# A change to a kernel

A Trainium2 kernel in raw Bass. Each change is traced through the code before it is run; then its result is given, and at the end why.

## The inputs

From the reference program:

~~~python
D_MODEL = 1024
BATCH = 1
SEQ = 512
DEPTH = 2
GRID_W = 64
CTX_LEN = 256
EXPAND = 2
D_INNER = EXPAND * D_MODEL
HG_HEAD_DIM = 128
HG_HEADS = D_INNER // HG_HEAD_DIM
HG_STREAMS = 5
FT_GROUPS = 8
FT_GROUP_DIM = D_INNER // FT_GROUPS
CHUNK = 64
N_MIXERS = 2
N_HGRN = (DEPTH + 1) // 2
N_FOURIER = DEPTH // 2
EPS = 1e-6
DEPTH_2 = 1
N_META = 16
D_RNN = 1024
N_RNN_HEADS = 4
RNN_HEAD_DIM = D_RNN // N_RNN_HEADS
RNN_CONV_WIDTH = 4
RG_LRU_C = 8.0
D_CONV = 1024
CONV_WIDTH = 31
D_FF = 2816
FFN_RESIDUAL_WEIGHT = 0.5
IN_SIZES = (D_RNN, D_RNN, D_CONV, D_CONV, D_MODEL, D_MODEL)
IN_TOTAL = sum(IN_SIZES)
IN_SPLITS = tuple(int(v) for v in np.cumsum(IN_SIZES)[:-1])
_drawn_inputs = setup_inputs
def setup_inputs(seed=0):
    out = dict(first_inputs(seed))
    for name, value in second_inputs(seed + 1).items():
        if name != "x":
            out[name + "_2"] = value
    return out
def setup_inputs(seed=0):
    import zlib
    import numpy as np
    out = dict(_drawn_inputs(seed))
    spreads = {}
    factors = {'ctx': 7.924,
     'c_ctx': 8.0,
     'ada_b': 4.779,
     'norm_g': 3.14,
     'hg_lb_logits': 6.511,
     'hg_norm_g': 4.358,
     'ffn1_norm_2': 6.461,
     'mix_norm_2': 6.388,
     'b_in_2': 9.824,
     'rnn_conv_b_2': 12.127,
     'rg_b_a_2': 61.123,
     'rg_b_x_2': 49.451,
     'conv_dw_b_2': 64.0,
     'conv_ln_g_2': 61.368,
     'conv_ln_b_2': 200.0,
     'conv_b_proj_2': 200.0,
     'ffn2_norm_2': 21.987,
     'final_norm_2': 21.067}
    for name, (base, spread) in spreads.items():
        noise = np.random.default_rng([zlib.crc32(name.encode()), seed]).standard_normal(out[name].shape)
        drawn = base * np.exp(spread * noise) if base else spread * noise
        out[name] = __import__('jax').numpy.asarray(drawn.astype(out[name].dtype))
    for name, factor in factors.items():
        out[name] = (out[name] * factor).astype(out[name].dtype)
    return out
~~~

## The kernel

This version passes the check below. Parts that the changes do not touch are left out, as marked.

~~~python
from contextlib import ExitStack
import numpy as np
import concourse.bass as bass
from concourse import mybir
F32 = mybir.dt.float32
F32R = mybir.dt.float32r
I32 = mybir.dt.int32
ALU = mybir.AluOpType
ACT = mybir.ActivationFunctionType
ds = bass.ds
P = 128
D = 1024
KD = D // P
E = 2048
HEADS = E // P
T = 512
TT = T // P
TC = 256
CT = TC // P
TA = TC + T
AT = TA // P
GROUPS = 8
META = 16
TM = META + T
HALF = TM // 2
DFF = 2816
FT = DFF // P
FF_GROUPS = (8, 8, 6)
DW = 31
RW = 4
EARLY = 4
Z_BANK = 2
EPS = 1e-6
LEVELS = 7
BLK = KD * P
BF = 258
_sizes = [("c", 2 * KD), ("ada_b0", 16), ("gate_b", 16), ("ada_b1", 16), ("norm_g0", KD), ("norm_g1", KD),
          ("lb", 2 * 2 * HEADS), ("hg_g", 1), ("final_g", KD), ("ffn1_g", KD), ("mix_g", KD),
          ("b_in", 48), ("rw", RW * KD), ("rb", KD), ("b_a", KD), ("b_x", KD), ("lam", KD),
          ("dw", DW * KD), ("dwb", KD), ("ln_g", KD), ("ln_b", KD), ("cpb", KD), ("ffn2_g", KD),
          ("out_g", KD)]
VEC = {}
_at = 0
# ... lines 44 to 51 left out
class Own:
    def __init__(self, eng, sem):
        self.eng, self.sem, self.base, self.i, self.per, self.n = eng, sem, 0, 0, 0, 0
    def mark(self, instruction):
        instruction.then_inc(self.sem, 1)
        self.n += 1
    def wait(self, lag=0):
        self.eng.wait_ge(self.sem, self.i * self.per + self.base + self.n - lag)
# ... lines 60 to 62 left out
    def enter(self, i, per):
        self.base += self.n
        self.n, self.i, self.per = 0, i, per
    def leave(self, trips):
        assert self.n == self.per, f"{self.sem.name}: {self.n} signals an iteration, not {self.per}"
        self.base += trips * self.per
        self.n, self.i, self.per = 0, 0, 0
class Region:
    def __init__(self, nc, start):
        self.nc, self.at, self.start = nc, start, start
    def take(self, name, shape, dt=F32):
        size = int(np.prod(shape[1:])) * 4
        tensor = self.nc.alloc_sbuf_tensor_at(name, shape, dt, offset=self.at)
        self.at += (size + 31) // 32 * 32
        return tensor
    def over(self):
        return Region(self.nc, self.at)
def woven(t, at, size, n, first):
    wide = t.shape[2]
    step = n + (wide if first == 0 else -wide)
    return bass.AP(t, at + first * wide, [[2 * wide, P], [2 * n, size // (2 * n)], [step, 2], [1, n]])
def both(t, size, n, half):
    wide = t.shape[2]
    step = wide + (n if half == 0 else -n)
    return bass.AP(t, half * n, [[2 * wide, P], [step, 2], [2 * n, size // (2 * n)], [1, n]])
# ... lines 88 to 92 left out
def program(nc, wts, ada_in, gate_in, x_in, ctx_in, meta_in, vec_in, mask_in, ident_in, dft_in, chan_in, out):
    nblocks = wts.shape[0]
    with ExitStack() as top:
        def sem(name):
            return top.enter_context(nc.semaphore(name))
        g = Region(nc, (nc.sbuf_base + 63) // 64 * 64)
        w_raw = g.take("w_raw", [P, 2, BLK])
        w_hi = g.take("w_hi", [P, 2, BLK], F32R)
        w_lo = g.take("w_lo", [P, 2, BLK], F32R)
# ... lines 102 to 115 left out
        lbt = g.take("lbt", [P, 6, 2 * HEADS])
        rgc = g.take("rgc", [P, 8, KD])
        r = g.over()
        x0 = r.take("x0", [P, KD, T])
        xc = r.take("xc", [P, KD, TC])
        st_sum, st_sq = r.take("st_sum", [P, 2, T]), r.take("st_sq", [P, T])
        st_tmp, st_tmpc = r.take("st_tmp", [P, 2, T]), r.take("st_tmpc", [P, 3, TC])
        r_tail = r.over()
        r = g.over()
        y_hi = r.take("y_hi", [P, HEADS, T], F32R)
        y_lo = r.take("y_lo", [P, HEADS, T], F32R)
        h = r.over()
        h_hi, h_lo = h.take("h_hi", [P, KD, T], F32R), h.take("h_lo", [P, KD, T], F32R)
        hc_hi, hc_lo = h.take("hc_hi", [P, KD, TC], F32R), h.take("hc_lo", [P, KD, TC], F32R)
        h_tail = h.over()
        q_st = h.take("q_st", [P, T])
        f_st = h.take("f_st", [P, 2, TA])
        v_st = h.take("v_st", [P, TA])
        z_st = h.take("z_st", [P, T])
        z_cur = h.take("z_cur", [P, T])
        Q = h.take("Q", [P, 2, T])
        K = h.take("K", [P, 2, TA])
        K_now = h.take("K_now", [P, 2, T])
        ksum = h.take("ksum", [P, T])
        f_tree = h.take("f_tree", [P, 2, TA])
        V = h.take("V", [P, AT, P])
        KT = h.take("KT", [P, 4, P])
        ST = h.take("ST", [P, TT, P])
# ... lines 144 to 149 stand in the diff
        ada_row = r_tail.take("ada_row", [2, 4, T])
        f = r.over()
        x1 = f.take("x1", [P, KD, T])
        n1 = {k: f.take(f"n1_{k}", [P, 2 if k == "tmp" else 1, T]) for k in ("sum", "sq", "tmp")}
        f_in = f.over()
        g_hi, g_lo = f.take("g_hi", [P, KD, T], F32R), f.take("g_lo", [P, KD, T], F32R)
        F_hi = f.take("F_hi", [P, TT, T], F32R)
        F_lo = f.take("F_lo", [P, TT, T], F32R)
        C_hi = f.take("C_hi", [P, 2, 2, 2, P], F32R)
        C_lo = f.take("C_lo", [P, 2, 2, 2, P], F32R)
        q = f_in.over()
# ... lines 161 to 166 left out
        raw = f.over()
# ... lines 168 to 172 left out
        b = g.over()
# ... lines 174 to 176 left out
        assert b.at <= r.at
        m = b.over()
# ... lines 179 to 181 left out
        m = b.over()
        a_hi, a_lo = m.take("a_hi", [P, KD, T], F32R), m.take("a_lo", [P, KD, T], F32R)
        gate = m.take("gate", [P, 2, KD, T])
        mk = m.over()
# ... lines 186 to 194 left out
        m = m.over()
        mg_hi, mg_lo = m.take("mg_hi", [P, KD, T], F32R), m.take("mg_lo", [P, KD, T], F32R)
        mt, centred_sq = m.take("mt", [P, 2, T]), m.take("centred_sq", [P, KD, T])
        m = b.over()
        fin = m.take("fin", [P, KD, T])
        ps = top.enter_context(nc.psum_tensor("ps", [P, 8, T], F32))
        w_loaded = [sem(f"w_loaded{s}") for s in range(2)]
        hi_ready = [sem(f"hi_ready{s}") for s in range(2)]
        lo_ready = [sem(f"lo_ready{s}") for s in range(2)]
        w_used = [sem(f"w_used{s}") for s in range(2)]
        vec_in_s, x_in_s, xc_in_s, const_in_s, dft_in_s, chan_in_s, x1_in_s, meta_in_s, out_s = [
            sem(n) for n in ("vec_loaded", "x_loaded", "ctx_loaded", "const_loaded", "dft_loaded",
                             "chan_loaded", "x1_loaded", "meta_loaded", "out_stored")]
        ident_in_s = sem("ident_loaded")
        ADA_LOADS = [(ada_raw[0][:], 0, 4), (ada_raw[1][:, 0:4], 4, 8), (ada_raw[1][:, 4:8], 8, 12),
                     (ada_raw[1][:, 8:12], 12, 16)]
        ada_part = sem("ada_part")
        ada_loaded = [sem(f"ada_loaded{n}") for n in range(len(ADA_LOADS))]
        gate_loaded, gate_used = sem("gate_loaded"), sem("gate_used")
        consts_set = sem("consts_set")
        small = {e: sem(f"small_{e}") for e in ("act", "dve")}
        own_s = {e: sem(f"own_{e}") for e in ("act", "dve")}
        ada_done, ada_copied = sem("ada_done"), sem("ada_copied")
        acc_free = sem("acc_free")
        pe_scan, act_scan, dve_scan = sem("pe_scan"), sem("act_scan"), sem("dve_scan")
        PE_SCAN, ACT_SCAN, DVE_SCAN = 18, 7, 11
        gates_ready = sem("gates_ready")
        k_grown, k_woven, tree_grown = sem("k_grown"), sem("k_woven"), sem("tree_grown")
# ... lines 223 to 228 stand in the diff
            return {k: sem(f"{tag}_{k}") for k in ("sum", "mean", "root", "tmp", "hi", "lo")}
        N0, N0C, N1, NFIN, NF1, NMIX, NF2, NOUT = [
            norm_sems(t) for t in ("n0", "n0c", "n1", "nfin", "nf1", "nmix", "nf2", "nout")]
        R0, R0C, RC, RF, RD1, RM, RD2 = [
            residual_sems(t) for t in ("r0", "r0c", "rc", "rf", "rd1", "rm", "rd2")]
        meta_scaled, meta_hi = sem("meta_scaled"), sem("meta_hi")
        ft_acc, pe_ft, act_ft, dve_ft = sem("ft_acc"), sem("pe_ft"), sem("act_ft"), sem("dve_ft")
        dft_split = {e: sem(f"dft_split_{e}") for e in ("act", "dve")}
        ffn = {}
        for f_ in ("f1", "f2"):
            sems = {k: sem(f"{f_}_{k}") for k in ("scaled", "gate", "up", "product", "hi", "lo")}
            ffn |= {f"{f_}{c}": (sems, n_ * 8) for n_, c in enumerate("abc")}
        RP = {t: {"res": sem(f"{t}_res")} for t in ("f1a", "f1b", "f2a", "f2b")}
        mx_acc, mx_act, mx_dve = sem("mx_acc"), sem("mx_act"), sem("mx_dve")
        ln_pe, ln_act, ln_dve = sem("ln_pe"), sem("ln_act"), sem("ln_dve")
        ln_norm, ln_silu, ln_hi, ln_lo = [sem(f"ln_{n}") for n in ("norm", "silu", "hi", "lo")]
        conv_done = sem("conv_done")
        YA = {"res": sem("projection_read")}
        mg_sum, mg_hi_s, mg_lo_s = sem("mg_sum"), sem("mg_hi_done"), sem("mg_lo_done")
# ... lines 248 to 251 left out
        def tree(l):
            if l == 0:
                return f_st[:]
            at = TA - (TA >> (l - 1))
            return f_tree[:, :, at:at + (TA >> l)]
# ... lines 257 to 260 left out
        class Stream:
            def __init__(self):
                self.base, self.i, self.per = 0, 0, 0
            def enter(self, i, per):
                self.i, self.per = i, per
            def leave(self, trips):
                self.base += trips * self.per
                self.i = self.per = 0
            def slot(self, k):
                return k % 2, self.i * (self.per // 2) + (self.base // 2 + k // 2)
            def wait_done(self, eng, k):
                s, use = self.slot(k)
                eng.wait_ge(w_used[s], use + 2)
        block = top.enter_context(nc.Block())
        @block.sync
        def _(sp):
# ... lines 277 to 280 left out
            with sp.Fori(0, nblocks // 2) as i:
                for s in range(2):
                    sp.wait_ge(lo_ready[s], i + 1)
                    sp.dma_start(w_raw[:, s], wts[ds(i * 2 + s, 1)].rearrange("a p n -> p (a n)")
                                 ).then_inc(w_loaded[s], 16)
        @block.gpsimd
        def _(pool):
# ... lines 288 to 290 left out
            pool.wait_ge(gate_used, 1)
            pool.dma_start(gate_raw[:], gate_in[0:1].rearrange("a p n -> p (a n)")).then_inc(gate_loaded, 16)
            with pool.Fori(0, HEADS - 1) as i:
# ... lines 294 to 300 left out
                pool.wait_ge(gate_used, i + 2)
                pool.dma_start(gate_raw[:], gate_in[ds(i + 1, 1)].rearrange("a p n -> p (a n)")
                               ).then_inc(gate_loaded, 16)
            pool.wait_ge(gates_ready, HEADS)
            for l in range(LEVELS):
                if l:
                    pool.wait_ge(tree_grown, (HEADS - 1) * LEVELS + l)
# ... lines 308 to 310 left out
            pool.wait_ge(w_used[1], 3 * HEADS + 1)
            pool.dma_start(x1[:], x_in).then_inc(x1_in_s, 16)
            pool.wait_ge(y_cut, HEADS)
# ... lines 314 to 317 left out
            pool.wait_ge(NOUT["lo"], KD)
# ... lines 319 to 321 left out
        def _(pe):
            st = Stream()
            def three(outs, whi, wlo, xhi, xlo, start, stop):
                for n, (w, x) in enumerate(((whi, xhi), (whi, xlo), (wlo, xhi))):
                    for o, xp in zip(outs, x):
                        last = nc.tensor.matmul(o, w, xp, start=start and n == 0,
                                                stop=stop and n == 2)
                return last
            def take(k):
                s, use = st.slot(k)
                pe.wait_ge(lo_ready[s], use + 2)
                return s
            def tiles(s, outs, xs, ks, start, stop, first=0):
                for n, k in enumerate(ks):
                    c = slice((first + n) * P, (first + n + 1) * P)
                    last = three(outs, w_hi[:, s, c], w_lo[:, s, c], *xs(k),
                                 start=start and n == 0, stop=stop and n == len(ks) - 1)
                return last
            def whole(hi, lo, a=0, b=T):
                return lambda k: ([hi[:, k, a:b]], [lo[:, k, a:b]])
            def halved(hi, lo):
                return lambda k: ([hi[:, k, 0:HALF], hi[:, k, HALF:TM]],
                                  [lo[:, k, 0:HALF], lo[:, k, HALF:TM]])
# ... lines 345 to 360 left out
            pe.sem_inc(w_used[0], 1)
            pe.sem_inc(w_used[1], 1)
            pe.sem_inc(gate_used, 1)
# ... lines 364 to 381 left out
            def tile(t):
                return slice(t * P, (t + 1) * P)
            def as_cut(N, xs, earlier=0):
                def of(k):
                    pe.wait_ge(N["lo"], k + 1 + earlier)
                    return xs(k)
                return of
# ... lines 389 to 406 stand in the diff
                        s = take(k)
                        free(k)
                        xs = whole(h_hi, h_lo)
                        tiles(s, [ps[:, a]], as_cut(N0, xs) if j is None and k == 0 else xs, range(4), True, False)
                    elif part == "b":
                        xs = whole(h_hi, h_lo)
                        last = tiles(k % 2, [ps[:, a]], as_cut(N0, xs) if j is None and k == 0 else xs,
                                     range(4, 8), False, True, 4)
                        if k in (0, 4):
                            last.then_inc(w_used[k % 2], 1)
                    elif part == "c":
                        xs = whole(hc_hi, hc_lo, 0, TC)
                        tiles(k % 2, [ps[:, c, 0:TC]], as_cut(N0C, xs) if j is None and k == 1 else xs,
                              range(8), True, True
                              ).then_inc(w_used[k % 2], 1)
                    else:
                        free(k)
                        pe.wait_ge(gate_used, i + 2)
                        nc.tensor.matmul(ps[:, c, 2:4], modulated[:, 0], ones_h[:, 0:2], start=True, stop=True)
                        s = take(k)
                        nc.tensor.matmul(ps[:, c, 0:2], modulated[:, 1], ones_h[:, 0:2], start=True, stop=True
                                         ).then_inc(w_used[s], 1)
# ... lines 429 to 492 left out
                    if j is None:
                        return
                    act(6)
                    nc.tensor.matmul(ps[:, 5], ones_h[:], osq[:], start=True, stop=True).then_inc(pe_scan, 1)
                project(0, "a"); turn_v(range(CT, AT)); project(0, "b"); diagonal(); level(0)
                project(1, "a"); level(1); turn_v(range(CT)); project(1, "b"); level(2)
                project(1, "c"); level(3); project(2, "a"); level(4); project(2, "b"); level(5)
# ... lines 500 to 505 stand in the diff
            with pe.Fori(0, HEADS - 1) as j:
# ... lines 507 to 515 stand in the diff
                    for a in range(2):
                        o = bank2(2 * a) if n == TM else [ps[:, 2 * a]]
                        for q in range(nb):
                            s = take(a * nb + q)
                            if q == 0:
                                pe.wait_ge(R["res"], i * 2 + (done + a + 1))
# ... lines 522 to 533 stand in the diff
                def project(k):
                    if i is None:
                        return
                    s = take(k)
                    pe.wait_ge(ft_acc, i * 4 + (k + 1))
                    xs = whole(g_hi, g_lo)
                    tiles(s, [ps[:, k % 2]], as_cut(N1, xs) if j is None and k == 0 else xs, range(8), True, True
                          ).then_inc(w_used[s], 1)
# ... lines 542 to 550 left out
                def over_tokens(a):
# ... lines 552 to 555 left out
                    for t in range(TT):
                        last = three([ps[:, 6 + a]], u_hi[:, a, tile(t)], u_lo[:, a, tile(t)],
                                     [F_hi[:, t]], [F_lo[:, t]], t == 0, t == TT - 1)
                    last.then_inc(pe_ft, 1)
                def over_channels(m_):
# ... lines 561 to 564 left out
                    for part, c0, n in ((0, 0, BF), (1, 256, 256)):
                        for kk in range(2):
                            last = three([ps[:, 4 + 2 * m_ + part, 0:n]], C_hi[:, part, kk, m_],
                                         C_lo[:, part, kk, m_], [p_hi[:, kk, c0:c0 + n]],
# ... lines 569 to 581 left out
            residual(RF, KD // 2, 2, whole(y_hi, y_lo), T)
            def feed_forward(tags, before_, N, last_tag, n, x_, h_, late_mean):
                halves_ = n == TM
                inner = halved(*x_) if halves_ else whole(*x_, META, TM)
                hs = halved(*h_) if halves_ else whole(*h_, META, TM)
                arriving = as_cut(N, inner)
# ... lines 588 to 591 left out
                def one(S, i, before, xs):
                    st.enter(i, 2)
                    for k, reader in ((0, "scaled"), (1, "up")):
# ... lines 595 to 598 left out
                        tiles(s, o, inner if k else xs, range(KD), True, True).then_inc(w_used[s], 1)
                before_R = before_
                for tag, count in zip(tags, FF_GROUPS):
# ... lines 602 to 615 left out
                    residual(R, KD // 2, 1, as_cut(S, hs, before + 1), n, count)
# ... lines 617 to 621 left out
            with pe.Fori(0, KD // 2) as i:
                st.enter(i, 14)
                for k in range(14):
                    s = take(k)
                    if k in WIDE:
                        p_ = WIDE.index(k)
                        pe.wait_ge(mx_acc, i * 14 + 3 + (WIDE[p_ - 2] if p_ > 1 else WIDE[p_ - 2] - 14))
                        xs = halved(n_hi, n_lo) if k < 6 else whole(n_hi, n_lo, META, TM)
                        o = bank2(2 * (p_ % 2)) if k < 6 else [ps[:, 2 * (p_ % 2)]]
                        tiles(s, o, xs if k else as_cut(NMIX, xs), range(KD), True, True).then_inc(w_used[s], 1)
# ... lines 632 to 636 left out
                    for m_ in range(2):
                        last = tiles(s, bank2(4 + 2 * m_), halved(xr_hi, xr_lo), range(2), True, True, 2 * m_)
                    last.then_inc(w_used[s], 1)
# ... lines 640 to 642 left out
            residual(YA, 2, 1, whole(a_hi, a_lo), T)
# ... lines 644 to 648 left out
            residual(YA, 1, 1, whole(a_hi, a_lo), T, done=4)
# ... lines 650 to 653 left out
            residual(YA, 1, 1, whole(a_hi, a_lo), T, done=6)
            residual(YA, KD // 2, 1, as_cut({"lo": ln_lo}, whole(n_hi, n_lo)), T, done=8)
            pe.wait_ge(YA["res"], 2 * KD + 2)
            residual(RM, KD // 2, 1, as_cut({"lo": mg_lo_s}, whole(mg_hi, mg_lo)), T)
# ... lines 658 to 661 left out
        def _(act):
# ... lines 663 to 665 left out
            def cut(k):
                s, use = st.slot(k)
                act.wait_ge(w_loaded[s], use * 16 + 16)
                act.wait_ge(w_used[s], use + 1)
                run(w_hi[:, s], w_raw[:, s], ACT.Copy).then_inc(hi_ready[s], 1)
            def after(k):
                st.wait_done(act, k)
                cut(k + 2)
# ... lines 674 to 678 left out
            def norm_hi(N, hi, tmp, shift):
                for k in range(KD):
                    act.wait_ge(N["tmp"], k + 1)
                    run(hi(k), tmp(k), ACT.Identity, bias=shift(k)).then_inc(N["hi"], 1)
# ... lines 683 to 707 left out
            root(N0, ps[:, 6], st_sq[:])
            cut(0)
            cut(1)
            norm_hi(N0, lambda k: h_hi[:, k], lambda k: st_tmp[:, k % 2], lambda k: ada0[:, k, 0:1])
            root(N0C, ps[:, 6, 0:TC], st_tmpc[:, 2])
            norm_hi(N0C, lambda k: hc_hi[:, k], lambda k: st_tmpc[:, k % 2], lambda k: ada0[:, k, 1:2])
            def act_head(i, j, f):
                def pe(n):
# ... lines 716 to 726 stand in the diff
                    else:
                        after(k)
                def stage(k):
                    if k != 4:
                        refill(k)
                    if i is None:
                        return
                    a, c = ps[:, Z_BANK if k == 4 else k % 2], ps[:, 2 + k % 2]
# ... lines 735 to 738 left out
                    elif k < 3:
# ... lines 740 to 744 left out
                    elif k == 3:
                        if j is not None:
                            pe(5)
                        run(v_st[:, TC:TA], a, ACT.Copy)
                        run(v_st[:, 0:TC], c[:, 0:TC], ACT.Copy).then_inc(acc_free, 1)
                    elif k == 4:
# ... lines 751 to 757 left out
                def copy(n, dst, src):
                    if j is not None:
                        pe(n)
                        run(dst, src, ACT.Copy).then_inc(act_scan, 1)
                def weave(l):
# ... lines 763 to 770 left out
                    run(K_now[:, l % 2], woven(K, TC, T, 2 ** l, 0), ACT.Copy).then_inc(k_woven, 1)
# ... lines 772 to 776 left out
                    if j is not None:
                        pe(18)
                        run(rt[:], ps[:, 5], ACT.Sqrt, bias=eps[:]).then_inc(act_scan, 1)
                def cut_output():
                    if f is not None:
                        act.wait_ge(y_ready, f + 1)
                        run(row(y_hi, f), ytmp[:], ACT.Copy).then_inc(y_hi_ready, 1)
# ... lines 784 to 809 stand in the diff
            st.enter(0, 6)
            act_head(1, 0, None)
            st.leave(1)
            with act.Fori(0, HEADS - 2) as f:
# ... lines 814 to 820 stand in the diff
            def residual(R, trips, nb, src, sq, sums, ahead=True, done=0):
                def one(i):
                    for a in range(2):
                        for q in range(nb):
                            if ahead or not isinstance(i, int):
                                after(a * nb + q)
                        if sums:
# ... lines 828 to 832 left out
                    st.leave(trips)
                else:
                    with act.Fori(0, trips - 1) as i:
                        st.enter(i, 2 * nb)
                        one(i)
                    st.leave(trips - 1)
                    one_last = trips - 1
# ... lines 840 to 850 stand in the diff
            root(N1, ps[:, 6], n1["sq"][:, 0])
            norm_hi(N1, lambda k: g_hi[:, k], lambda k: n1["tmp"][:, k % 2], lambda k: ada1[:, k, 0:1])
            act.wait_ge(dft_in_s, 16)
            run(F_hi[:], F_raw[:], ACT.Copy).then_inc(dft_split["act"], 1)
            act.wait_ge(chan_in_s, 16)
            run(C_hi[:], C_raw[:], ACT.Copy).then_inc(dft_split["act"], 1)
            act.wait_ge(dft_split["dve"], 2)
            def act_group(i, j):
# ... lines 859 to 862 left out
                def stage(k):
# ... lines 864 to 870 left out
                    if k < 2:
                        run(u_st[:, k], ps[:, k % 2], ACT.Copy).then_inc(ft_acc, 1)
                    else:
                        run(zf_st[:, k - 2], ps[:, k % 2], ACT.Silu).then_inc(ft_acc, 1)
                def hi(n, dst, src):
                    if j is not None:
                        pe(n)
                        run(dst, src, ACT.Copy).then_inc(act_ft, 1)
                def tail(m_):
# ... lines 880 to 882 left out
                    run(o_sb[:], ps[:, 5 + 2 * m_, 0:256], ACT.Copy).then_inc(act_ft, 1)
                    dve(5 + 2 * m_)
                    run(row(y_hi, j * 2 + m_), yg[:], ACT.Copy).then_inc(act_ft, 1)
                if i is not None:
                    after(0)
                hi(1, u_hi[:, 0], ps[:, 4])
                hi(1, u_hi[:, 1], ps[:, 5])
# ... lines 890 to 893 left out
                hi(2, p_hi[:, 0], ps[:, 6])
                hi(3, p_hi[:, 1], ps[:, 7])
# ... lines 896 to 911 left out
            def raw_residual(R, N, trips, nb, src, hi, gain, sq):
                for i in range(trips):
                    st.enter(0, 2 * nb)
                    for a in range(2):
# ... lines 916 to 919 left out
                        run(hi(m_), src(m_), ACT.Identity, bias=zero[:], scale=gain(m_)).then_inc(N["hi"], 1)
# ... lines 921 to 924 left out
            run(xg_hi[:, :, 0:META], meta_g[:], ACT.Copy).then_inc(meta_hi, 1)
# ... lines 926 to 934 left out
            def feed_forward(tags, last_R, n, last, gated, product, hi, aside):
                c0 = TM - n
                def one(S, j, before, passed):
# ... lines 938 to 944 left out
                    run(row(hi, i)[:, c0:TM], product[:, 0:n], ACT.Copy).then_inc(S["hi"], 1)
# ... lines 946 to 962 left out
            with act.Fori(0, KD // 2) as i:
# ... lines 964 to 989 left out
                for a in range(2):
                    dve(2 + a)
                    run(xr_hi[:, a], xr[:, a], ACT.Copy).then_inc(mx_act, 1)
# ... lines 993 to 1016 left out
                for a in range(2):
                    dve(9 + a)
                    run(row(a_hi, i * 2 + a), yst[:, a], ACT.Copy).then_inc(mx_act, 1)
# ... lines 1020 to 1039 left out
            for a in range(2):
                after(a)
                for k in range(4 * a, 4 * a + 4):
# ... lines 1043 to 1045 left out
                    run(n_hi[:, k, 0:T], cv[:, k], ACT.Copy).then_inc(ln_hi, 1)
            st.leave(1)
            with act.Fori(0, KD // 2) as i:
                st.enter(i, 2)
                for a in range(2):
                    after(a)
                    act.wait_ge(mg_sum, i * 2 + (a + 1))
                    run(row(mg_hi, i * 2 + a), mt[:, a], ACT.Copy).then_inc(mg_hi_s, 1)
# ... lines 1054 to 1063 left out
        def _(dve):
# ... lines 1065 to 1068 left out
            def cut(k):
                s, use = st.slot(k)
                dve.wait_ge(hi_ready[s], use + 1)
                tt(w_lo[:, s], w_raw[:, s], w_hi[:, s].bitcast(F32), ALU.subtract).then_inc(lo_ready[s], 1)
            def after(k):
                cut(k + 2)
# ... lines 1075 to 1082 left out
            def norm_apply(N, src, gain, shift, tmp, rt_, hi, lo, inverted=False):
# ... lines 1084 to 1086 left out
                for k in range(KD + 1):
                    if k < KD:
                        if k > 1:
                            dve.wait_ge(N["lo"], k - 1)
                        stt(tmp(k), src(k), gain(k), rt_, ALU.mult, ALU.mult).then_inc(N["tmp"], 1)
                    if k:
                        dve.wait_ge(N["hi"], k)
                        stt(lo(k - 1), tmp(k - 1), shift(k - 1), hi(k - 1).bitcast(F32), ALU.add, ALU.subtract
                            ).then_inc(N["lo"], 1)
# ... lines 1096 to 1112 left out
            for tag in ("f1a", "f2a"):
                dve.sem_inc(ffn[tag][0]["scaled"], 1)
                dve.sem_inc(ffn[tag][0]["up"], 1)
                dve.sem_inc(ffn[tag][0]["lo"], 1)
# ... lines 1117 to 1123 left out
            lb = vec[:, VEC["lb"]:VEC["lb"] + 4 * HEADS].rearrange("p (n c) -> p n c", n=2)
            own.link(tt(lbt[:, 0], lb[:, 0], lb[:, 1], ALU.max))
            tt(lbt[:, 1:3], lb, lbt[:, 0:1].broadcast_to([P, 2, 2 * HEADS]), ALU.subtract).then_inc(consts_set, 1)
# ... lines 1127 to 1161 left out
            cut(0)
            cut(1)
# ... lines 1164 to 1171 left out
            norm_apply(N0, lambda k: x0[:, k], lambda k: scale[:, 0, k:k + 1], lambda k: ada0[:, k, 0:1],
                       lambda k: st_tmp[:, k % 2], st_sq[:], lambda k: h_hi[:, k], lambda k: h_lo[:, k], inverted=True)
            norm_apply(N0C, lambda k: xc[:, k], lambda k: scale[:, 1, k:k + 1], lambda k: ada0[:, k, 1:2],
                       lambda k: st_tmpc[:, k % 2], st_tmpc[:, 2], lambda k: hc_hi[:, k], lambda k: hc_lo[:, k])
            dve.wait_ge(const_in_s, 16)
            def dve_head(i, j, f):
                def pe(n):
                    dve.wait_ge(pe_scan, j * PE_SCAN + n)
# ... lines 1180 to 1187 stand in the diff
                    s, use = st.slot(5)
                    dve.wait_ge(gate_loaded, i * 16 + 16)
                    dve.wait_ge(w_loaded[s], use * 16 + 16)
                    dve.wait_ge(w_used[s], use - 1)
                    for n in range(KD):
                        for a, raw in enumerate((gate_raw[:], w_raw[:, s])):
                            src = raw[:, n * P:(n + 1) * P]
                            if n == 0:
# ... lines 1196 to 1201 left out
                            else:
                                last.then_inc((gate_used, lo_ready[s])[a], 1)
                def prepare():
# ... lines 1205 to 1210 left out
                    for d in range(2):
                        own.mark(ts(f_st[:, d], f_st[:, d], lbt[:, 5, ds(i + d * HEADS, 1)],
                                    lbt[:, 4, ds(i + d * HEADS, 1)], ALU.mult, ALU.add))
# ... lines 1214 to 1225 left out
                def merge(l):
# ... lines 1227 to 1233 left out
                    def grow(t, t0, size, half):
                        m0, m_ = t0 // (2 * n), size // (2 * n)
                        by = [prev[:, d, m0:m0 + m_, (1 - half) ^ d] for d in range(2)]
                        return tt(both(t, size, n, half), both(t, size, n, half), paired(*by, n), ALU.mult)
# ... lines 1238 to 1276 left out
                def cut_output():
                    if f is not None:
                        dve.wait_ge(y_hi_ready, f + 1)
                        tt(row(y_lo, f), ytmp[:], row(y_hi, f).bitcast(F32), ALU.subtract).then_inc(y_cut, 1)
# ... lines 1281 to 1288 left out
                        after(4)
                        after(5)
                        prepare()
                    invert_root()
                    gate_output()
                    cut_output()
                    return
# ... lines 1296 to 1319 stand in the diff
                next_block(5)
            st.enter(0, 6)
            dve_head(0, None, None)
            st.leave(1)
            st.enter(0, 6)
            dve_head(1, 0, None)
            st.leave(1)
            with dve.Fori(0, HEADS - 2) as f:
                st.enter(f, 6)
                own.enter(f, PER["head"])
# ... lines 1330 to 1339 stand in the diff
                def one(i, cuts):
                    for a in range(2):
                        for q in range(nb - 1):
                            if cuts:
                                after(a * nb + q)
                        st.wait_done(dve, a * nb + nb - 1)
                        m_ = i * 2 + (a + done)
# ... lines 1347 to 1358 left out
                st.leave(n_loop)
                if not ahead:
                    st.enter(0, 2 * nb)
                    one(trips - 1, False)
                    st.leave(1)
                if sums:
                    close_sums(R, N, *sums)
# ... lines 1366 to 1378 stand in the diff
                         vec[:, VEC["norm_g1"]:VEC["norm_g1"] + KD], ALU.add, ALU.mult))
            norm_apply(N1, lambda k: x1[:, k], lambda k: scale[:, 2, k:k + 1], lambda k: ada1[:, k, 0:1],
                       lambda k: n1["tmp"][:, k % 2], n1["sq"][:, 0], lambda k: g_hi[:, k], lambda k: g_lo[:, k])
            dve.wait_ge(dft_split["act"], 1)
            tt(F_lo[:], F_raw[:], F_hi[:].bitcast(F32), ALU.subtract).then_inc(dft_split["dve"], 1)
            dve.wait_ge(dft_split["act"], 2)
            flat = "p a b c d -> p (a b c d)"
            tt(C_lo[:].rearrange(flat), C_raw[:].rearrange(flat), C_hi[:].rearrange(flat).bitcast(F32),
               ALU.subtract).then_inc(dft_split["dve"], 1)
            dve.wait_ge(dft_split["dve"], 2)
            def dve_group(i, j):
                def lo(n, dst, src, hi):
                    if j is not None:
                        dve.wait_ge(act_ft, j * 8 + n)
                        tt(dst, src, hi.bitcast(F32), ALU.subtract).then_inc(dve_ft, 1)
                def next_block(k):
                    if i is not None:
                        after(k)
                def mirror(m_):
# ... lines 1398 to 1402 left out
                    tt(yf[:, 1:256], e[:, 1:256], o_sb[:, 1:256], ALU.subtract)
# ... lines 1404 to 1408 left out
                    tt(row(y_lo, j * 2 + m_), yg[:], row(y_hi, j * 2 + m_).bitcast(F32), ALU.subtract
                       ).then_inc(dve_ft, 1)
                next_block(0)
                lo(1, u_lo[:, 0], ps[:, 4], u_hi[:, 0])
                lo(2, u_lo[:, 1], ps[:, 5], u_hi[:, 1])
                next_block(1)
                lo(3, p_lo[:, 0], ps[:, 6], p_hi[:, 0])
                lo(4, p_lo[:, 1], ps[:, 7], p_hi[:, 1])
                next_block(2)
                mirror(0)
                next_block(3)
# ... lines 1420 to 1430 left out
            def raw_residual(R, N, trips, nb, src, factor, gain, hi, lo, add):
                with dve.Fori(0, trips) as i:
                    st.enter(i, 2 * nb)
                    for a in range(2):
# ... lines 1435 to 1440 left out
                        dve.wait_ge(N["hi"], m_ + 1)
                        stt(lo(m_), src(m_), gain(m_), hi(m_).bitcast(F32), ALU.mult, ALU.subtract
                            ).then_inc(N["lo"], 1)
# ... lines 1444 to 1459 left out
            own.link(tt(xg_lo[:, :, 0:META], meta_g[:], xg_hi[:, :, 0:META].bitcast(F32), ALU.subtract))
# ... lines 1461 to 1476 left out
            def feed_forward(tags, last_R, N, n, last, rate_, gated, product, hi, lo, meanwhile):
                c0 = TM - n
                def one(S, j, before, aside, passed=0):
# ... lines 1480 to 1488 left out
                    dve.wait_ge(S["lo"], i + (before + 1))
# ... lines 1490 to 1494 left out
                    dve.wait_ge(S["hi"], i + (before + 1))
                    tt(row(lo, i)[:, c0:TM], product[:, 0:n], row(hi, i)[:, c0:TM].bitcast(F32),
                       ALU.subtract).then_inc(S["lo"], 1)
# ... lines 1498 to 1513 left out
            def final_norm(ks):
                def of():
                    for k in ks:
                        own.mark(stt(hb[:, k, META:TM], x1[:, k], col("final_g", k), n1["sq"][:, 0],
                                     ALU.mult, ALU.mult))
                    if ks[-1] == KD - 1:
# ... lines 1520 to 1530 left out
            with dve.Fori(0, KD // 2) as i:
# ... lines 1532 to 1539 left out
                def tap(a, t):
# ... lines 1541 to 1547 left out
                    elif t == 1:
# ... lines 1549 to 1571 left out
                for t in range(RW):
                    for a in range(2):
# ... lines 1574 to 1579 left out
                        elif t < RW - 1:
                            own.mark(stt(xr[:, a], src, w_, xr[:, a], ALU.mult, ALU.add))
                        elif a == 0:
# ... lines 1583 to 1587 left out
                for a in range(2):
                    actv(1 + a)
                    tt(xr_lo[:, a], xr[:, a], xr_hi[:, a].bitcast(F32), ALU.subtract).then_inc(mx_dve, 1)
# ... lines 1591 to 1619 left out
                for a in range(2):
                    actv(7 + a)
                    tt(row(a_lo, i * 2 + a), yst[:, a], row(a_hi, i * 2 + a).bitcast(F32), ALU.subtract
# ... lines 1623 to 1643 left out
            for k in range(KD):
                tt(cv[:, k], cv[:, k], ps[:, 6], ALU.subtract).then_inc(ln_dve, 1)
# ... lines 1646 to 1652 left out
            for a in range(2):
                gated(0, a, 6)
                for k in range(4 * a, 4 * a + 5):
                    if k < 4 * a + 4:
                        stt(cv[:, k], cv[:, k], col("ln_g", k), lroot, ALU.mult, ALU.mult).then_inc(ln_norm, 1)
                    if k > 4 * a:
                        dve.wait_ge(ln_hi, k)
                        tt(n_lo[:, k - 1, 0:T], cv[:, k - 1], n_hi[:, k - 1, 0:T].bitcast(F32), ALU.subtract
                           ).then_inc(ln_lo, 1)
            st.leave(1)
            with dve.Fori(0, KD // 2) as i:
                st.enter(i, 2)
                for a in range(2):
# ... lines 1666 to 1673 left out
                    tt(row(mg_lo, m_), mt[:, a], row(mg_hi, m_).bitcast(F32), ALU.subtract).then_inc(mg_lo_s, 1)
# ... lines 1675 to 1686 left out
            for k in range(KD):
                stt(fin[:, k], hb[:, k, META:TM], col("out_g", k), n2["sq"][:, 0, 0:T], ALU.mult, ALU.mult
                    ).then_inc(NOUT["lo"], 1)
def _cols(a):
    return np.asarray(a).reshape(-1, P).T
def _blocks(w, ks=None):
    w = np.asarray(w)
    k, m = w.shape[0] // P, w.shape[1] // P
    tiles = w.reshape(k, P, m, P).transpose(2, 1, 0, 3)
    groups, at = [], 0
    for n in ks or (KD,) * (k // KD):
        part = tiles[:, :, at:at + n]
        if n < KD:
            part = np.concatenate([part, np.zeros((m, P, KD - n, P), w.dtype)], axis=2)
        groups.append(part.reshape(m, P, BLK))
        at += n
    return groups
def _stream(i):
    out = []
    a1 = _blocks(i["ada_w"][1])[0]
    hg = _blocks(i["hg_w_in"][0])[0].reshape(5, HEADS, P, BLK)
    for h in range(HEADS):
        out += [*hg[:, h], a1[h]]
    wo = _blocks(i["hg_w_out"][0])
    out += [*wo[0][:EARLY], *wo[1][:EARLY]]
    for m in range(EARLY, KD):
        out += [wo[0][m], wo[1][m]]
    fi = _blocks(i["ft_w_in"][0])[0].reshape(2, HEADS, P, BLK)
# ... lines 1715 to 1719 left out
    def feed_forward(name):
        gu, down = _blocks(i[name + "_w_gu_2"][0])[0], _blocks(i[name + "_w_down_2"][0], FF_GROUPS)
        blocks, at = [], 0
        for n, d in zip(FF_GROUPS, down):
            for j in range(at, at + n):
                blocks += [gu[j], gu[FT + j]]
            blocks += list(d)
            at += n
        return blocks
    out += feed_forward("ffn1")
    wi = _blocks(i["w_in_2"][0])[0].reshape(6, KD, P, BLK)
# ... lines 1731 to 1746 left out
def _vectors(i):
    c = np.stack([_cols(i["c"][0]), _cols(i["c_ctx"])], axis=2).reshape(P, 2 * KD)
    lb = np.asarray(i["hg_lb_logits"]).reshape(2, 2, HEADS, P).transpose(3, 0, 1, 2).reshape(P, -1)
    b0, b1 = _cols(i["ada_b"][0]), _cols(i["ada_b"][1])
    parts = [c, b0[:, :16], b0[:, 16:], b1[:, 16:], b1[:, :16], _cols(i["norm_g"][0]), _cols(i["norm_g"][1]), lb,
# ... lines 1752 to 1757 left out
    return np.ascontiguousarray(np.concatenate(parts, axis=1))
# ... lines 1759 to 1773 left out
    return masks, np.eye(P, dtype=np.float32), np.ascontiguousarray(seq), np.ascontiguousarray(chan)
# ... lines 1775 to 1791 left out
~~~

## The check

Each version is built for the chip and then run in the instruction-level simulator with its race detector on. The run must end, and the outputs must be finite and agree with the reference within bounds. A version can fail by a data race, a semaphore race, a deadlock, NaN or inf, wrong values, a read of memory that it has not written, or a refusal by the build. The simulator fills memory that was never written with NaN and refuses most reads of bytes that still belong to an earlier tile.

## Change 1, to the kernel above

~~~diff
--- before.py
+++ after.py
@@ -144,6 +144,8 @@
         states = h.take("states", [P, 5, 2, P])
         osq, rt, ytmp = h.take("osq", [P, T]), h.take("rt", [P, T]), h.take("ytmp", [P, T])
         masks = h.take("masks", [P, LEVELS + 1, P], I32)
+        kept = h.over()
+        kept_hi, kept_lo = kept.take("kept_hi", [P, EARLY, P], F32R), kept.take("kept_lo", [P, EARLY, P], F32R)
         gate_raw = h.take("gate_raw", [P, BLK])
         modulated = h.take("modulated", [P, 2, P])
         ada_raw = (r_tail.take("ada_raw0", [P, 4, BLK]), h_tail.take("ada_raw1", [P, 12, BLK]))
@@ -223,6 +225,7 @@
         y_ready, y_hi_ready = sem("y_ready"), sem("y_hi_ready")
         y_cut = sem("y_cut")
         z_taken = sem("z_taken")
+        kept_s, early_done = sem("kept_hi_done"), sem("early_done")
         def residual_sems(tag):
             return {k: sem(f"{tag}_{k}") for k in ("res", "sq", "add")}
         def norm_sems(tag):
@@ -389,18 +392,21 @@
             def pe_head(i, j):
                 def free(k):
                     pe.wait_ge(acc_free, i * 6 + (k + (1 if k else 0)))
-                def begin_output(k, part):
-                    xs = whole(y_hi, y_lo)
-                    if part == "a":
+                parts = iter([(k, n) for k in range(2 * EARLY) for n in range(2)])
+                def begin_output():
+                    k, n = next(parts)
+                    xs = as_cut({"lo": y_cut}, whole(y_hi, y_lo))
+                    if n == 0:
                         s = take(k)
                         pe.wait_ge(acc_free, HEADS * 6 + 2)
-                        tiles(s, [ps[:, k]], xs, range(4), True, False)
-                    elif part == "b":
-                        tiles(k % 2, [ps[:, k]], xs, range(4, 8), False, False, 4).then_inc(w_used[k % 2], 1)
+                    at = k // EARLY * KD
+                    ks = range(at, at + 4) if n == 0 else range(at + 4, min(at + 8, HEADS - 1))
+                    last = tiles(k % 2, [ps[:, k % EARLY]], xs, ks, k < EARLY and n == 0, False, 4 * n)
+                    if n:
+                        last.then_inc(w_used[k % 2], 1)
                 def project(k, part):
                     if i is None:
-                        if k < EARLY:
-                            begin_output(k, part)
+                        begin_output()
                         return
                     a, c = Z_BANK if k == 4 else k % 2, 2 + k % 2
                     if part == "a":
@@ -500,6 +506,9 @@
                 project(2, "c"); level(6); project(3, "a"); turn_k(0); project(3, "b"); outer(0)
                 turn_k(1); project(3, "c"); outer(1); turn_k(2); project(4, "a"); outer(2)
                 project(4, "b"); output(); project(5, "ada"); norm()
+                if i is None:
+                    begin_output()
+                    begin_output()
             st.enter(0, 6)
             pe_head(0, None)
             st.leave(1)
@@ -507,9 +516,14 @@
                 st.enter(j, 6)
                 pe_head(j + 1, j)
             st.leave(HEADS - 1)
-            st.enter(0, EARLY)
+            st.enter(0, 2 * EARLY)
             pe_head(None, HEADS - 1)
             st.leave(1)
+            pe.wait_ge(kept_s, EARLY)
+            pe.wait_ge(y_cut, HEADS)
+            for k in range(EARLY):
+                three([ps[:, k]], kept_hi[:, k], kept_lo[:, k], [y_hi[:, HEADS - 1]], [y_lo[:, HEADS - 1]], False, True
+                      ).then_inc(early_done, 1)
             def residual(R, trips, nb, xs, n, nk=KD, done=0):
                 with pe.Fori(0, trips) as i:
                     st.enter(i, 2 * nb)
@@ -522,12 +536,6 @@
                             tiles(s, o, xs, range(q * KD, q * KD + nk), q == 0, q == nb - 1
                                   ).then_inc(w_used[s], 1)
                 st.leave(trips)
-            st.enter(0, EARLY)
-            for k in range(EARLY):
-                s = take(k)
-                tiles(s, [ps[:, k]], as_cut({"lo": y_cut}, whole(y_hi, y_lo)), range(8, 16), False, True
-                      ).then_inc(w_used[s], 1)
-            st.leave(1)
             residual(RC, (KD - EARLY) // 2, 2, whole(y_hi, y_lo), T, done=EARLY)
             mean(N1, T, n1["sum"][:, 0])
             def pe_group(i, j):
@@ -716,11 +724,20 @@
                     act.wait_ge(pe_scan, j * PE_SCAN + n)
                 def dve(n):
                     act.wait_ge(dve_scan, j * DVE_SCAN + n)
+                def early_after(k):
+                    if i is not None or j is None:
+                        return
+                    st.wait_done(act, k)
+                    if EARLY <= k + 2 < 2 * EARLY:
+                        s, use = st.slot(k + 2)
+                        act.wait_ge(w_loaded[s], use * 16 + 16)
+                        act.wait_ge(gate_used, HEADS + 1)
+                        run(kept_hi[:, k + 2 - EARLY], w_raw[:, s, BLK - P:BLK], ACT.Copy).then_inc(kept_s, 1)
+                    cut(k + 2)
                 def refill(k):
                     if i is None:
-                        if j is not None and k < EARLY:
-                            after(k)
-                    elif k == 3:
+                        return
+                    if k == 3:
                         s, _ = st.slot(5)
                         st.wait_done(act, k)
                         act.sem_inc(hi_ready[s], 1)
@@ -784,26 +801,34 @@
                 weave(0)
                 copy(1, V[:, CT:AT].rearrange("p t v -> p (t v)"), ps[:, 6])
                 stage(0)
+                early_after(0)
                 weave(1)
                 copy(5, V[:, 0:CT].rearrange("p t v -> p (t v)"), ps[:, 6, 0:TC])
                 weave(2)
                 weave(3)
                 stage(1)
+                early_after(1)
                 weave(4)
                 weave(5)
+                early_after(2)
                 weave(6)
                 stage(2)
+                early_after(3)
                 kt = KT[:].rearrange("p t v -> p (t v)")
                 copy(11, kt, ps[:, 6])
                 copy(13, kt, ps[:, 6])
                 stage(3)
+                early_after(4)
                 copy(15, kt[:, 0:2 * P], ps[:, 6, 0:2 * P])
                 cut_output()
+                early_after(5)
                 refill(4)
                 squares_of_output()
                 stage(4)
+                early_after(6)
                 stage(5)
                 root_of_output()
+                early_after(7)
             st.enter(0, 6)
             act_head(0, None, None)
             st.leave(1)
@@ -814,7 +839,7 @@
                 st.enter(f, 6)
                 act_head(f + 2, f + 1, f)
             st.leave(HEADS - 2)
-            st.enter(0, EARLY)
+            st.enter(0, 2 * EARLY)
             act_head(None, HEADS - 1, HEADS - 2)
             st.leave(1)
             act_head(None, None, HEADS - 1)
@@ -840,11 +865,8 @@
                     for a in range(2):
                         if sums:
                             square_one(R, one_last * 2 + a, src(one_last * 2 + a), sq, 2)
-            st.enter(0, EARLY)
             for k in range(EARLY):
-                after(k)
                 square_one(RC, k, x1[:, k], n1["sq"][:, 0], 2)
-            st.leave(1)
             residual(RC, (KD - EARLY) // 2, 2, lambda m_: row(x1, m_), n1["sq"][:, 0], True, done=EARLY)
             fetch_root()
             act.wait_ge(N1["sum"], 1)
@@ -1180,8 +1202,17 @@
                 def mine(n):
                     dve.wait_ge(dve_scan, j * DVE_SCAN + n)
                 def next_block(k):
-                    if i is not None or k < EARLY:
+                    if i is not None:
                         after(k)
+                def early_after(k):
+                    if i is not None:
+                        return
+                    if EARLY <= k + 2 < 2 * EARLY:
+                        s, use = st.slot(k + 2)
+                        dve.wait_ge(kept_s, k + 3 - EARLY)
+                        tt(kept_lo[:, k + 2 - EARLY], w_raw[:, s, BLK - P:BLK],
+                           kept_hi[:, k + 2 - EARLY].bitcast(F32), ALU.subtract)
+                    cut(k + 2)
                 def modulation():
                     if i is None:
                         return
@@ -1296,24 +1327,29 @@
                 merge(0)
                 merge(1)
                 next_block(0)
+                early_after(0)
                 merge(2)
                 merge(3)
+                early_after(1)
                 merge(4)
                 next_block(1)
                 merge(5)
+                early_after(2)
                 merge(6)
                 next_block(2)
+                early_after(3)
                 invert_root()
                 passed(0)
                 gate_output()
-                if i is None:
-                    next_block(3)
+                early_after(4)
                 mine(9)
                 passed(1)
                 cut_output()
                 take_z()
+                early_after(5)
                 mine(10)
                 passed(2)
+                early_after(6)
                 modulation()
                 next_block(4)
                 prepare()
@@ -1330,10 +1366,11 @@
                 dve_head(f + 2, f + 1, f)
             st.leave(HEADS - 2)
             own.leave(HEADS - 2)
-            st.enter(0, EARLY)
+            st.enter(0, 2 * EARLY)
             dve_head(None, HEADS - 1, HEADS - 2)
+            dve_head(None, None, HEADS - 1)
+            after(2 * EARLY - 1)
             st.leave(1)
-            dve_head(None, None, HEADS - 1)
             def residual(R, trips, nb, out_row, factor, n, sums, N=None, ahead=True, done=0):
                 if sums and not done:
                     open_sums(R, *sums)
@@ -1366,13 +1403,10 @@
             dve.wait_ge(x1_in_s, 16)
             sums = (n1["sum"][:, 0], n1["sq"][:, 0])
             open_sums(RC, *sums)
-            st.enter(0, EARLY)
             for k in range(EARLY):
-                st.wait_done(dve, k)
+                dve.wait_ge(early_done, k + 1)
                 stt(x1[:, k], ps[:, k], gates[:, k, 0:1], x1[:, k], ALU.mult, ALU.add).then_inc(RC["res"], 1)
-                after(k)
                 add_square(RC, k, *sums)
-            st.leave(1)
             residual(RC, (KD - EARLY) // 2, 2, lambda m_: row(x1, m_), lambda m_: row(gates, m_)[:, 0:1], T,
                      sums, N1, done=EARLY)
             own.link(stt(scale[:, 2], ada1[:, 8:16, 0:1].rearrange("p k n -> p (k n)"), 1.0,
~~~

### Trace

1. The hunks in order.
- SBUF map: `kept_hi` and `kept_lo`, each [P, 4, 128], laid over `gate_raw`.
- Semaphores: `kept_s` and `early_done` are new.
- `begin_output` on PE: now 16 parts over blocks k = 0..7, banks `k % EARLY` = 0..3, waits on `y_cut`. `project` calls it for every part when `i is None`.
- Two extra `begin_output()` calls after `norm()`.
- PE tail: `st.enter(0, 2 * EARLY)`, then waits on `kept_s` and `y_cut`, then four `three(...)` products of head 15, each incrementing `early_done`.
- The old PE loop over k in range(4) with tiles 8..15 goes.
- ACT: `early_after(0..7)` copies the last tile of blocks 4..7 into `kept_hi` and cuts block k + 2. `refill` returns when `i is None`. The later `after(k)` calls go.
- DVE: `early_after(0..6)` writes `kept_lo`, then `after(2 * EARLY - 1)`. The RC loop waits on `early_done`.

2. Bytes of the overlay. `gate_raw` is BLK * 4 = 1024 * 4 = 4096 bytes per partition. `kept_hi` is 4 * 128 * 4 = 2048 and `kept_lo` the same, 4096 in all. `kept` is taken from `h.over()` just before `gate_raw`, so it covers `gate_raw` exactly and `modulated` stays clear. The map does not grow.

3. Is `gate_raw` dead when `kept_hi` is written? The last load is issued in the pool loop at i = 14, for head 15. PE starts `gate_used` at 1, and DVE adds one per head in its modulation, so 16 heads make 17. ACT waits `gate_used, HEADS + 1` = 17 before the write. That is after the last read of the raw gate block, and that read followed the load. Closed by `act.wait_ge(gate_used, HEADS + 1)`.

4. Count of parts. The calls to `project` in one head are 0a, 0b, 1a, 1b, 1c, 2a, 2b, 2c, 3a, 3b, 3c, 4a, 4b, 5ada: 14. With the two added, 16 = 8 blocks * 2 parts, so `next(parts)` never runs out. The mapping is:
- 0a → (0,0), 0b → (0,1), 1a → (1,0), 1b → (1,1)
- 1c → (2,0), 2a → (2,1), 2b → (3,0), 2c → (3,1)
- 3a → (4,0), 3b → (4,1), 3c → (5,0), 4a → (5,1)
- 4b → (6,0), 5ada → (6,1), then (7,0), (7,1)

The stream holds `wo[0][:EARLY]` and then `wo[1][:EARLY]`, which matches k = 0..3 and 4..7.

5. Accumulation bits. Block k < 4 has start True on its first tile only. Blocks 4..7 have start False into bank k % 4, so they add onto the first halves. The Trainium skill's PSUM page says a matmul without `first_mm` accumulates where the bit is set. Each group has its own bank, so no group clears another's bits. The tail products use start False and stop True, and add head 15. Tiles 0..7, 8..14 and 15 together are the complete sum.

6. Which heads does each part need? For k = 0..3, n = 0 reads heads 0..3 and n = 1 reads 4..7, with `y_cut` waits up to 8. For (4,0), `at` = 8, so heads 8..11 and `y_cut` >= 12. For (4,1), `range(12, min(16, 15))` is 12, 13, 14, and `as_cut` waits `y_cut` >= 13, 14, 15 in turn.

7. Who gives the fifteenth `y_cut`? DVE's `cut_output` with f adds one. The loop `dve.Fori(0, HEADS - 2)` runs f = 0..13 and gives 14. The fifteenth is f = 14, inside `dve_head(None, HEADS - 1, HEADS - 2)`, so in the same head round in which PE runs its early parts. It first does `dve.wait_ge(y_hi_ready, f + 1)` = 15, and that comes from ACT's `cut_output` in `act_head(None, HEADS - 1, HEADS - 2)`.

8. Can ACT reach that `cut_output` while PE stands in project(3,"b")? ACT's order is copy(11), copy(13), stage(3), early_after(4), copy(15), then `cut_output()`. With j = 15, `copy(n, ...)` runs `pe(n)`, that is `act.wait_ge(pe_scan, 15 * 18 + n)`. So it needs `pe_scan` >= 283 and then >= 285 before the fifteenth `y_hi_ready`.

9. What is `pe_scan` when PE reaches 3b? The bodies of the turns and levels are left out, but the waits fix their numbering. First turn_v = 1 (`copy(1, ...)`), diagonal 2, level(0) 3, level(1) 4, second turn_v = 5 (`copy(5, ...)`). Levels 2..6 make 6..10, and turn_k(0) = 11 (`copy(11, kt, ...)`). Then outer(0) 12, turn_k(1) 13, outer(1) 14, turn_k(2) 15, outer(2) 16, output 17, norm 18, which equals `PE_SCAN`. PE's order is `project(3, "a"); turn_k(0); project(3, "b"); outer(0)` and then `turn_k(1)`. On entering 3b at j = 15 the count is at most 270 + 11 = 281.

10. The cycle at 3b:
- PE waits `y_cut` >= 15 before the tile of head 14, ahead of outer(0) and turn_k(1) in its own program.
- DVE cannot give it before `y_hi_ready` >= 15.
- ACT cannot give that before `copy(13, ...)` passes at `pe_scan` >= 283.
- `pe_scan` stops at 281, because turn_k(1) is behind the waiting PE.

Could another engine raise `pe_scan`, or could PE pass the wait? The wait is a plain `pe.wait_ge` in program order. The printed `pe_scan` increment is on a PE matmul, and the counts of step 9 account for all 18. Nothing printed breaks the cycle.

11. Could `y_cut` carry an extra count? `pool.wait_ge(y_cut, HEADS)` and the new `pe.wait_ge(y_cut, HEADS)` both treat 16 as all heads complete. The only printed increment is the one in `cut_output`. With a surplus of one the final waits would pass before head 15, so the fourteen of step 7 stand.

12. Does an earlier stop occur? Parts 0a to 3a need `y_cut` <= 12, and 13 or 14 are due from the preceding rounds. Block 4 needs its cut by early_after(2) on ACT, which waits for block 2's use at part (2,1), call 2a. That is before 3a, and `level` results in between are not blocked by it. The DVE side has early_after(2) after merge(5), ahead of its `cut_output`. The lines inside `merge` are left out, so their exact waits are not followed further.

13. The remaining places, briefly. DVE's `kept_lo` write waits `kept_s` >= k + 3 - EARLY, 1..4 for k = 2..5, which matches ACT's order. PE's tail waits only `kept_s` and `y_cut` >= 16, and the DVE cut of head 15 comes after the `kept_lo` writes in DVE program order. The `early_done` waits 1..4 match four increments. Block 8 and 9 cuts fall to early_after(6) and early_after(7) on ACT, and to early_after(6) and `after(7)` on DVE. These counts agree.

14. Weighing. The overlay, the part count, the accumulation and the new semaphores hold up. The fault met first, and on every schedule, is the wait for head 14's cut at project(3,"b") of the last head: PE holds back turn_k(1), which ACT's `copy(13, ...)` needs before it can produce that same cut. The forecast is a hang of PE, ACT and DVE in the last head.

Verdict before the run: it deadlocks (chance of passing: 4 in 100).

### Result

The version deadlocked.

~~~text
DeadlockException: Deadlock detected!
simulate(): machine quiescent with 12 timeline(s) still parked — deadlock:
  Core 0: PE waits for DVE, DVE waits for PE.
  The program has branches, so an instruction said to be still to come may never run.
  Core 0: PE is stuck at I-1188 (Matmult, kernel.py:330): y_cut (Sem142) is 14 and must be >= 15. DVE I-6854 (TensorTensor, kernel.py:1311) would add 1, but comes 13 instructions after I-6834, where DVE is stuck; 1 more instruction would add to it.
  Core 0: DVE is stuck at I-6834 (EventSemaphore, just before kernel.py:1288): pe_scan (Sem133) is 281 and must be >= 282. PE I-1196 (Matmult, kernel.py:485) would add 1, but comes 7 instructions after I-1188, where PE is stuck; 6 more instructions would add to it.
  Core 0: ACT is stuck at I-4661 (Activation, kernel.py:778): pe_scan (Sem133) is 281 and must be >= 283. PE I-1196 (Matmult, kernel.py:485) would add 1, but comes 7 instructions after I-1188, where PE is stuck; 6 more instructions would add to it.
  Core 0: PL is stuck at I-272 (DMACopy, kernel.py:317): y_cut (Sem142) is 14 and must be >= 16. DVE I-6854 (TensorTensor, kernel.py:1311) would add 1, but comes 13 instructions after I-6834, 
~~~

## Trying a fix

Step 10's cycle: PE at `y_cut` 14 of 15, DVE at `pe_scan` 281 of 282, ACT at 281 of 283; the PL line is cut. Head 14's tiles must follow `outer(2)`, and both `early_after(4)` calls, which need block 4 finished, must follow `cut_output()`.

~~~diff
--- before.py
+++ after.py
@@ -393,5 +393,8 @@
                 def free(k):
                     pe.wait_ge(acc_free, i * 6 + (k + (1 if k else 0)))
-                parts = iter([(k, n) for k in range(2 * EARLY) for n in range(2)])
+                order = [(k, n) for k in range(2 * EARLY) for n in range(2)]
+                swap = 2 * EARLY + 1
+                order[swap], order[swap + 1] = order[swap + 1], order[swap]
+                parts = iter(order)
                 def begin_output():
                     k, n = next(parts)
@@ -407,5 +410,6 @@
                 def project(k, part):
                     if i is None:
-                        begin_output()
+                        for _ in range({"3c": 0, "4a": 0, "4b": 2}.get(f"{k}{part}", 1)):
+                            begin_output()
                         return
                     a, c = Z_BANK if k == 4 else k % 2, 2 + k % 2
@@ -508,6 +512,6 @@
                 project(4, "b"); output(); project(5, "ada"); norm()
                 if i is None:
-                    begin_output()
-                    begin_output()
+                    for _ in range(3):
+                        begin_output()
             st.enter(0, 6)
             pe_head(0, None)
@@ -819,7 +823,7 @@
                 copy(13, kt, ps[:, 6])
                 stage(3)
-                early_after(4)
                 copy(15, kt[:, 0:2 * P], ps[:, 6, 0:2 * P])
                 cut_output()
+                early_after(4)
                 early_after(5)
                 refill(4)
@@ -1342,8 +1346,8 @@
                 passed(0)
                 gate_output()
-                early_after(4)
                 mine(9)
                 passed(1)
                 cut_output()
+                early_after(4)
                 take_z()
                 early_after(5)
~~~

At 3b PE now runs (5,0), which needs only heads 8 to 11. Parts (4,1) and (5,1) run at 4b, after `outer(2)`, when head 14's cut no longer needs later PE work. The calls still total 8 + 2 + 2 + 1 + 3 = 16. Blocks 4 and 5 finish before `output()`, so both refills precede `passed(2)` safely. The risks are waits in left-out bodies and a race in the tail that the hang hid. Chance of passing: 77 in 100.

The patched version passed the check.

The run confirms that the five hunks together end the hang; it was not run on a chip, and no hunk was tested alone. The patch cures the fault, but "must follow `outer(2)`" overstates: the last count that ACT's `cut_output` needs is 285, from `turn_k(2)`, so 4a looks possible, `passed` being left out. In the last head 3c and 4a stay empty, and three parts follow `norm()`.

## Why change 1 failed

The deciding rule is from the code: each engine stops at a `wait_ge` in its own program, so a wait must not stand ahead of a signal that its own producer needs. Before the change, tiles 8 to 15 ran in a loop after `pe_head`, where PE's scan signals were already issued. The same semaphore waits would hang a chip (not run).

The trace in hindsight. The forecast was right, and step 10 decided it, resting on the count in step 9. The account in steps 8, 10 and 14 is incomplete: it closes the cycle through ACT's `copy(13, ...)` alone, while DVE is already held, at a `pe_scan` wait in left-out lines, before it reaches the `y_hi_ready` wait, so PE and DVE form a shorter cycle. Step 14 is wrong that the new semaphores hold up, and step 13 compares only counts: DVE's `early_after(4)` waits for `kept_s` >= 3 ahead of its `cut_output()`, ACT gives that count only after block 4 is finished, and block 4 ends with the same part (4,1). ACT's own `early_after(4)` also waits for block 4 ahead of its `cut_output()`, so a second cycle stood behind the reported one, and the patch removes both. The numbering in step 9 was inferred from left-out bodies, and step 12 left the inside of `merge` open; the failing run settles the numbering at that point and shows that no earlier stop occurred. That run did not settle the sums in step 5 or the overlay in step 3. The patched version, which keeps the overlay and every sum, passed the check with them.

To carry over. When a consumer's work is moved into the round that still produces its input, write down for each new wait every signal of the waiting engine that the producer needs, directly or through another engine, and check that each of them comes before the wait in the waiting engine's program order.
